# A change to a kernel

A Trainium2 kernel in raw Bass. Each change is traced through the code before it is run; then its result is given, and at the end why.

## The inputs

From the reference program:

~~~python
D_MODEL = 1024
BATCH = 1
SEQ = 1024
DEPTH = 2
CHUNK = 64
HEAD_DIM = 64
A_HEADS = 8
A_LEFT_CHUNKS = 8
A_BAND = (A_LEFT_CHUNKS + 1) * CHUNK
A_MAX_REL = 128
A_WIDTH = A_HEADS * HEAD_DIM
B_HEADS = 8
B_KV_HEADS = 2
B_WINDOW = 128
B_LEFT_CHUNKS = B_WINDOW // CHUNK - 1
B_BAND = (B_LEFT_CHUNKS + 1) * CHUNK
B_WIDTH = B_HEADS * HEAD_DIM
B_KV_WIDTH = B_KV_HEADS * HEAD_DIM
D_FF = ((8 * D_MODEL // 3 + 255) // 256) * 256
ROPE_THETA = 10000.0
EPS = 1e-6
NEG_INF = -1e30
IN_WIDTH = 3 * A_WIDTH + B_WIDTH + 2 * B_KV_WIDTH + 2 * D_MODEL
kernel_name = "hybrid_chunk_relbias_swa_sink_gated"
_drawn_inputs = setup_inputs
def setup_inputs(seed: int = 0) -> dict:
    key = jax.random.key(seed)
    ks = jax.random.split(key, 14)
    f32 = jnp.float32
    nrm = lambda k, shape, sc: jax.random.normal(k, shape, f32) * sc
    return {
        "x": nrm(ks[0], (BATCH, SEQ, D_MODEL), 1.0),
        "g_mix": 1.0 + nrm(ks[1], (DEPTH, D_MODEL), 0.02),
        "w_in": nrm(ks[2], (DEPTH, D_MODEL, IN_WIDTH), D_MODEL ** -0.5),
        "b_gate": nrm(ks[3], (DEPTH, 2 * D_MODEL), 0.01),
        "rel_table": nrm(ks[4], (DEPTH, 2 * A_MAX_REL + 1, A_HEADS), 0.5),
        "sinks": nrm(ks[5], (DEPTH, B_HEADS), 0.5),
        "w_branch_a": nrm(ks[6], (DEPTH, A_WIDTH, D_MODEL), A_WIDTH ** -0.5),
        "w_branch_b": nrm(ks[7], (DEPTH, B_WIDTH, D_MODEL), B_WIDTH ** -0.5),
        "w_out": nrm(ks[8], (DEPTH, D_MODEL, D_MODEL), D_MODEL ** -0.5),
        "g_ffn": 1.0 + nrm(ks[9], (DEPTH, D_MODEL), 0.02),
        "w_gate_up": nrm(ks[10], (DEPTH, D_MODEL, 2 * D_FF), D_MODEL ** -0.5),
        "w_down": nrm(ks[11], (DEPTH, D_FF, D_MODEL), D_FF ** -0.5),
        "g_final": 1.0 + nrm(ks[12], (D_MODEL,), 0.02),
    }
def setup_inputs(seed=0):
    import zlib
    import numpy as np
    out = dict(_drawn_inputs(seed))
    spreads = {}
    factors = {'g_mix': 8.0, 'b_gate': 8.0, 'sinks': 8.0, 'g_ffn': 2.674, 'g_final': 2.888}
    for name, (base, spread) in spreads.items():
        noise = np.random.default_rng([zlib.crc32(name.encode()), seed]).standard_normal(out[name].shape)
        drawn = base * np.exp(spread * noise) if base else spread * noise
        out[name] = __import__('jax').numpy.asarray(drawn.astype(out[name].dtype))
    for name, factor in factors.items():
        out[name] = (out[name] * factor).astype(out[name].dtype)
    return out
~~~

## The kernel

This version passes the check below. Parts that the changes do not touch are left out, as marked.

~~~python
from contextlib import ExitStack
import concourse.bass as bass
from concourse import mybir
F32 = mybir.dt.float32
F32R = mybir.dt.float32r
ALU = mybir.AluOpType
ACT = mybir.ActivationFunctionType
P = 128
SEQ = 1024
D = 1024
DEPTH = 2
KT = D // P
HALF = 512
NHALF = SEQ // HALF
CHUNK = 64
HD = 64
HEADS = 8
FIRST_PIECE = 2 * P
LAG = 4
NPROBS = 3
NSTAT = 8
GROUPS = 4
NBLK = SEQ // P
A_BLOCKS = 5
A_COLS = A_BLOCKS * P
# ... lines 26 to 28 left out
FF_TILES = D_FF // P
FF_A, FF_B = 6, 5
FF_PIECES = FF_TILES // (FF_A + FF_B)
XK = KT // 2
PAIRS = FF_TILES // 2
PRODUCTS = 7
# ... lines 35 to 41 left out
UP_ORDER = tuple((q, i) for i in UP_FIRST for q in range(2)) + tuple((q, i) for q in range(2, FF_TILES) for i in range(PRODUCTS))
# ... lines 43 to 47 left out
RING_USES = tuple(len(range(r, STEPS, RING_STEPS)) for r in range(RING_STEPS))
OUT_PARTS = ((0, 0, 4), (0, 4, 8), (1, 0, 3), (1, 3, 6), (1, 6, 8))
EPS = 1e-6
NEG = -1e30
PROJ_TILES = 2 + 4 * GROUPS
# ... lines 53 to 78 stand in the diff
    return i % 2, i // 2
def bank_of_half(hh):
    return hh % 4 if hh < HEAD_HALVES else hh % 2
def h_slot(k):
    return (k + XK) % KT
def up_place(q, i):
    return 2 * UP_FIRST.index(i) + q if q < 2 else PRODUCTS * q + i
def take_place(q, i):
    j = UP_TAKES.index(i)
# ... lines 88 to 104 left out
def build(nc, x_t, w_lin, w_gu, w_dn_a, w_dn_b, gains, gate_bias, rel, sink_in, rope_in, consts_in, out_t):
    ctx = ExitStack()
    with ctx:
        def sem(name):
            return ctx.enter_context(nc.semaphore(name))
        KB = 1024
        arena = ctx.enter_context(nc.sbuf_tensor("arena", [P, 207 * 256 + 128], F32))
        base = 16512
        def at(name, shape, dtype, offset):
            return nc.alloc_sbuf_tensor_at(name, shape, dtype, offset=base + offset)
        H, X, R = 0, 64 * KB, 96 * KB
        RING, TAB = R + 72 * KB, R + 96 * KB
        h_hi = at("h_hi", [P, KT, SEQ], F32R, H)
# ... lines 118 to 139 stand in the diff
        op_at = [KB * k for k in (0, 16, 32, 144, 128, 112, 96)]
        op_hi = [at(f"op_hi{i}", [P, XK, HALF], F32R, op_at[i]) for i in range(PRODUCTS)]
# ... lines 142 to 148 left out
        first_sum, second_sum, third_sum = (at(n, [P, HALF], F32, TAB + 2 * KB * i)
                                            for i, n in enumerate(("first_sum", "second_sum", "third_sum")))
        ff_block = [at(f"ff_block{i}", [P, HALF], F32, (TAB + 6 * KB, X, X + 2 * KB, X + 4 * KB)[i]) for i in range(4)]
# ... lines 152 to 169 left out
        rope = at("rope", [P, 2, SEQ], F32, TAB)
# ... lines 171 to 182 left out
        def bank(b):
            return ps[:, b, :]
# ... lines 185 to 190 left out
        v_ps = bank(7)
# ... lines 192 to 201 left out
        tile_used = sem("tile_used")
        proj_done = sem("proj_done")
# ... lines 204 to 210 stand in the diff
        rope_step = sem("rope_step")
        rope_ready = sem("rope_ready")
        v_staged = sem("v_staged")
        v_turned = sem("v_turned")
        v_ready = sem("v_ready")
        rel_loaded = sem("rel_loaded")
        masks_made = sem("masks_made")
        scores_done = sem("scores_done")
        scores_free = sem("scores_free")
        sink_max = sem("sink_max")
        max_ready = sem("max_ready")
        turned = sem("turned")
        turned_ready = sem("turned_ready")
        head_done = sem("head_done")
# ... lines 225 to 227 left out
        total_ready = sem("total_ready")
# ... lines 229 to 236 left out
        rstd_ready = sem("rstd_ready")
# ... lines 238 to 309 left out
        def _(sp):
            sp.dma_start(gain[:, :, :], gains).then_inc(gain_loaded, 16)
            def load(slot, src, t):
                sp.wait_ge(tile_ready, t + 1)
                kt = src.shape[1] // P
                sp.dma_start(w_raw[slot][:, 0:kt, :].rearrange("p k n -> p (k n)"), src).then_inc(tile_loaded[slot], 16)
# ... lines 316 to 334 left out
            def load_dn(L, i, pr):
                piece, half = ((0, 0), (0, 1), (1, 0), (1, 1))[i]
                whole, k = (w_dn_a, pr) if pr < FF_A else (w_dn_b, pr - FF_A)
                first = (L * FF_PIECES + piece) * KT + half * XK
                src = whole[bass.ds(first, XK)][:, :, k * P:(k + 1) * P].rearrange("m p n -> p m n")
# ... lines 340 to 346 left out
            def load_act(L, st):
                i, pr = divmod(st, PAIRS)
                wait_apart(sp, ff_kept[i], 16 * (L * PAIRS + pr + 1))
                if st < RING_STEPS:
                    sp.wait_ge(up_split, (L + 1) * UP_STEPS)
                else:
                    sp.wait_ge(step_done, L * STEPS + st - RING_STEPS + 1)
                sp.dma_start(act_raw[st % RING_STEPS][:, :], ff_dram[i, pr]).then_inc(act_loaded[st % RING_STEPS], 16)
            def load_x(L, k, half):
                if k == 0 and half == 0:
                    for kept in x_kept:
                        wait_apart(sp, kept, 32 * (L + 1))
                    for kept in x_kept_late:
                        wait_apart(sp, kept, 16 * (L + 1))
                    for kept in ff_kept:
                        wait_apart(sp, kept, 16 * PAIRS * (L + 1))
# ... lines 363 to 369 stand in the diff
                    load(n % 2, w_lin[L * LIN_TILES + LIN_TILES - KT + OUT_ORDER[n]], L * TILES + LIN_TILES - KT + n)
                load_up(L, 0)
# ... lines 372 to 418 left out
        def _(pe):
# ... lines 420 to 427 left out
            def tokens(half):
                return slice(half * HALF, (half + 1) * HALF)
# ... lines 430 to 445 left out
            def last_columns(half):
                if half == 0:
                    pe.wait_ge(last_added, 3 * XK)
                    pe.wait_ge(x_new, 8 * DEPTH + 4)
                    for b in range(XK):
                        mm = pe.matmul(bank(5)[:, b:b + 1], last_sum[:, b * P:(b + 1) * P], ones[:, :], start=True, stop=True)
                else:
                    pe.wait_ge(rstd_ready, 2 * DEPTH + 1)
                    for part in range(XK + 1):
                        if part > 0:
                            pe.wait_ge(last_squared, 3 * XK + part)
                        src = last_sum[:, HALF:SEQ] if part == 0 else last_sq[part + 1][:, :]
                        for b in range(XK):
                            mm = pe.matmul(bank(XK + b)[:, 0:1], src[:, b * P:(b + 1) * P], ones[:, :], start=part == 0, stop=part == XK)
                mm.then_inc(col_done, 1)
            def last_spread(half):
                pe.wait_ge(rstd_col_ready, 2 * DEPTH + half + 1)
                for b in range(XK):
                    mm = pe.matmul(bank(6 + half)[:, b * P:(b + 1) * P], rstd_col[:, XK * half + b:XK * half + b + 1].to_broadcast([P, P]),
                                   ident[:, :], start=True, stop=True)
                mm.then_inc(rstd_done, 1)
            def emptied(L, hh):
                kind, _, _, n = kind_of_half(hh)
                if kind in ("qa", "ka"):
                    pe.wait_ge(plain_staged, L * PLAINS + n + 1)
                elif kind in ("va", "vb"):
                    pe.wait_ge(v_staged, L * VALUES + n + 1)
                else:
                    pe.wait_ge(rope_step, 2 * (L * ROPES + n) + 1)
            def proj_step(L, hh, k):
                t, half = divmod(hh, NHALF)
                b, slot = bank_of_half(hh), t % 2
                if k == 0:
# ... lines 479 to 485 stand in the diff
                    pe.wait_ge(x_new, 8 * L + 5 + hh)
                j = TILE_ORDER[k]
                mm = three(bank(b), slot, j, h_hi[:, h_slot(j), tokens(half)], h_lo[:, h_slot(j), tokens(half)], k == 0, k == KT - 1,
                           (hh, k) == (2, KT - LAG) or half == 0 and k == 0 and hh != 2)
                if k == KT - 1:
                    mm.then_inc(proj_done, 1)
            def turn_values(L, hh):
                _, _, half, n = kind_of_half(hh)
                pe.wait_ge(v_staged, L * VALUES + n + 1)
                if n > 0:
                    pe.wait_ge(v_ready, L * VALUES + n)
                for j in range(4):
                    mm = pe.transpose(v_ps[:, j * P:(j + 1) * P], stage[:, j * P:(j + 1) * P], ident[:, :])
# ... lines 499 to 524 stand in the diff
                pe.wait_ge(softened, L * UNITS + u + 1)
                if u > 0:
# ... lines 527 to 529 left out
                nb = key_blocks(mixer, p)
                first = 0 if mixer == "A" else 2 - nb
                for j in range(nb):
                    mm = pe.transpose(t_ps[:, j * P:(j + 1) * P], probs[u % NPROBS][:, (first + j) * P:(first + j + 1) * P],
                                      ident[:, :])
                mm.then_inc(turned, 1)
# ... lines 536 to 544 stand in the diff
                    mm = pe.matmul(o_ps, probs_t[u % 2][:, j * P:(j + 1) * P], v[:, p + 1 - nb + j, e * HD:(e + 1) * HD],
                                   start=(j == 0), stop=(j == nb - 1))
                mm.then_inc(head_done, 1)
            def turn_pair(L, u):
# ... lines 549 to 553 left out
                pe.transpose(p_ps, o_tok[:, u // 2 % 2, :], ident[:, :]).then_inc(pair_turned, 1)
            def gate_step(L, i, k):
                which, half = divmod(i, 2)
                if k == 0:
                    if half == 0:
                        pe.wait_ge(tile_ready, L * TILES + PROJ_TILES + which + 3)
                    if i < 2:
                        emptied(L, PROJ_HALVES - 2 + i)
                    else:
                        pe.wait_ge(logit_ready, L * 4 * KT + i - 1)
                mm = three(bank(i % 2), which, k, h_hi[:, h_slot(k), tokens(half)], h_lo[:, h_slot(k), tokens(half)], k == 0, k == KT - 1,
                           half == 0 and k == 0)
# ... lines 566 to 572 stand in the diff
                        proj_step(L, 1, k)
                    if k == KT:
                        sum_columns(2 * L)
                    if k >= LAG:
                        proj_step(L, 2, k - LAG)
                        proj_step(L, 3, k - LAG)
                    if k == KT + 1:
                        spread_rstd(2 * L)
# ... lines 581 to 613 stand in the diff
                    for half in range(NHALF):
                        pe.wait_ge(logit_ready, L * 4 * KT + 4 * n + 2 * half + which - 3)
                        for k in range(KT):
                            mm = three(bank(2 * which + half), (slot + which) % 2, k, h_hi[:, h_slot(k), tokens(half)],
                                       h_lo[:, h_slot(k), tokens(half)], k == 0, k == KT - 1, half == 0 and k == 0)
                        mm.then_inc(gate_done, 1)
            def branches(L, n, t, slot):
                pe.wait_ge(o_ready, (L + 1) * KT)
                pe.wait_ge(tile_ready, t + 3)
                for half in range(NHALF):
                    pe.wait_ge(mix_ready, L * NHALF * KT + NHALF * n + half + 1)
                    for which in range(2):
                        for k in range(KT // 2):
                            mm = three(bank(4 + 2 * half + which), slot, 4 * which + k, o_hi[:, 4 * which + k, tokens(half)],
# ... lines 628 to 630 left out
            def project_out(L, n, s, first):
                pe.wait_ge(tile_ready, L * TILES + PROJ_TILES + 3 * KT + n + 3)
                for half in range(NHALF):
                    pe.wait_ge(x_mid, L * NHALF * KT + NHALF * n + half + 1)
                    for k in range(KT):
                        if first:
                            pe.wait_ge(m_ready, L * MIX_PARTS + k + 1 + (half if k == KT - 1 else 0))
                        mm = three(bank(2 * s + half), s, k, o_hi[:, k, tokens(half)], o_lo[:, k, tokens(half)],
# ... lines 639 to 719 left out
        def _(act):
            def tokens(half):
                return slice(half * HALF, (half + 1) * HALF)
# ... lines 723 to 729 left out
            def take_tile(n, i, total):
# ... lines 731 to 735 left out
                if i == KT - 1:
                    act.activation(h_hi[:, h_slot(k), :], x_sb[:, k, :], ACT.Copy, scale=gain_of(n, k)).then_inc(h_hi_ready, 1)
            def rms(n):
                act.wait_ge(col_done, n + 1)
                act.activation(rms_col[:, :], bank(5)[:, 0:NBLK], ACT.Sqrt, bias=eps[:, :], scale=1.0 / D).then_inc(rms_ready, 1)
            def take_rstd(n):
                act.wait_ge(rstd_done, n + 1)
                act.activation(rstd[:, :], flat[:, 6 * HALF:8 * HALF], ACT.Copy).then_inc(rstd_ready, 1)
            def load_rel(L, g):
                for e in range(2):
                    for r in range(2):
                        rows, cols = slice(r * 64, r * 64 + 64), slice(r * 64, r * 64 + 9 * CHUNK)
                        act.dma_start(rel_sb[rows, e, cols], rel[L * HEADS + 2 * g + e, rows, cols]).then_inc(rel_loaded, 16)
# ... lines 749 to 800 stand in the diff
                act.wait_ge(max_ready, L * UNITS + u + 1)
                st = stat[:, u % NSTAT, :]
                buf = probs[u % NPROBS]
                if mixer == "B":
                    act.activation(st[:, 4:5], st[:, 2:3], ACT.Exp)
                act.activation(buf[:, c0:c1], buf[:, c0:c1], ACT.Exp, bias=st[:, 1:2], accum_out=st[:, 3:4]).then_inc(softened, 1)
            def take_turned(L, u):
                mixer, _, _, p = unit(u)
                cols = key_blocks(mixer, p) * P
                act.wait_ge(turned, L * UNITS + u + 1)
                if u >= 2:
                    act.wait_ge(head_done, L * UNITS + u - 1)
                act.activation(probs_t[u % 2][:, 0:cols], t_ps[:, 0:cols], ACT.Copy).then_inc(turned_ready, 1)
            def take_pair(L, u):
                mixer, g, _, p = unit(u)
                act.wait_ge(pair_turned, L * (UNITS // 2) + u // 2 + 1)
                if u == 1:
                    act.wait_ge(x_saved, 16 * (L + 1))
# ... lines 819 to 832 stand in the diff
                        take_turned(L, s - 2)
                    if s >= 4 and s % 2 == 1:
# ... lines 835 to 853 stand in the diff
                    act.activation(o_hi[:, j, :], x_sb[:, j, :], ACT.Copy).then_inc(o_hi_ready, 1)
            def open_gates(L, n):
# ... lines 856 to 860 left out
            def collect(L, pos):
                k = OUT_ORDER[pos]
                act.wait_ge(x_mid, L * NHALF * KT + NHALF * (pos + 1) + 4)
# ... lines 864 to 872 left out
            def scale_late(L, i):
                cols = slice(0, SEQ) if i == 0 else tokens(i - 1)
# ... lines 875 to 1078 left out
        def _(dve):
            def tokens(half):
                return slice(half * HALF, (half + 1) * HALF)
# ... lines 1082 to 1100 left out
            def add_squares(total, first):
# ... lines 1102 to 1104 left out
                else:
                    dve.wait_ge(sum_ready, total + 1)
                    dve.tensor_tensor(sumsq[:, :], sumsq[:, :], squares[:, :], ALU.add).then_inc(sum_ready, 1)
# ... lines 1108 to 1110 left out
            def prepare(L):
                for e in range(2):
                    dve.memset(rel_sb[0:64, e, 9 * CHUNK:A_COLS], NEG)
                    last = dve.memset(rel_sb[64:128, e, 0:CHUNK], NEG)
                last.then_inc(masks_made, 1)
                dve.wait_ge(masks_made, L + 1)
            def take_half(L, hh):
                kind, g, half, n = kind_of_half(hh)
# ... lines 1119 to 1168 stand in the diff
                    dve.tensor_tensor(rope[:, i, :], rope[:, i, :], rstd[:, :], ALU.mult).then_inc(rope_scaled, 1)
                dve.wait_ge(rope_scaled, 2 * (L + 1))
            def row_max(L, u):
                mixer, g, e, p = unit(u)
                c0, c1 = score_columns(mixer, p)
                if mixer == "A":
                    if u % UNITS_PER_GROUP == 0:
                        dve.wait_ge(rel_loaded, (L * GROUPS + g + 1) * 64)
# ... lines 1177 to 1181 left out
                if u >= NPROBS:
                    dve.wait_ge(turned, L * UNITS + u - NPROBS + 1)
                if c0 % P:
                    dve.memset(buf[:, 0:c0], 0.0)
                wait_apart(dve, scores_done, L * UNITS + u + 1)
                dve.tensor_tensor_reduce(buf[:, c0:c1], s_ps(c1 - c0), bias, 1.0, -3e38,
                                         ALU.add, ALU.max, st[:, 0:1]).then_inc(scores_free, 1)
                dve.wait_ge(scores_free, L * UNITS + u + 2)
                if mixer == "A":
                    dve.tensor_scalar(st[:, 1:2], st[:, 0:1], -1.0, None, ALU.mult).then_inc(max_ready, 1)
# ... lines 1192 to 1198 stand in the diff
                st = stat[:, u % NSTAT, :]
                dve.wait_ge(softened, L * UNITS + u + 1)
                total = st[:, 3:4]
# ... lines 1202 to 1208 stand in the diff
                dve.wait_ge(head_done, L * UNITS + u + 1)
                dve.wait_ge(inverse_ready, L * UNITS + u + 1)
                if e == 0 and u >= 4:
                    dve.wait_ge(pair_turned, L * (UNITS // 2) + u // 2 - 1)
                dve.tensor_scalar(o_tok[:, u // 2 % 2, e * HD:(e + 1) * HD], o_ps, stat[:, u % NSTAT, 6:7], None,
                                  ALU.mult).then_inc(head_free, 1)
# ... lines 1215 to 1244 stand in the diff
                for j in range(KT):
                    dve.wait_ge(o_hi_ready, L * KT + j + 1)
                    dve.tensor_tensor(o_lo[:, j, :], x_sb[:, j, :], o_hi[:, j, :], ALU.subtract).then_inc(o_ready, 1)
            def mix_half(L, n, half, last=False):
                dve.wait_ge(branch_done, L * NHALF * KT + NHALF * n + half + 1)
                for which in range(2):
                    opened = 2 * which + half if last else 2 * half + which
                    dve.wait_ge(gate_ready, L * 4 * KT + 4 * n + opened + 1)
                    g = gated[:, which, half, :]
                    dve.tensor_tensor(g, g, bank(4 + 2 * half + which), ALU.mult).then_inc(branch_gated, 1)
                dve.wait_ge(branch_gated, 2 * (L * NHALF * KT + NHALF * n + half + 1))
# ... lines 1256 to 1610 left out
def kernel(x, g_mix, w_in, b_gate, rel_table, sinks, w_branch_a, w_branch_b, w_out, g_ffn, w_gate_up, w_down, g_final):
# ... lines 1612 to 1621 left out
    A, B = HEADS * HD, HEADS * HD
# ... lines 1623 to 1652 left out
    index = np.clip(np.arange(P)[:, None] + far - np.arange(A_COLS)[None, :], -128, 128) + 128
    rel = np.moveaxis(rel_table[:, index, :], 3, 1).reshape(DEPTH * HEADS, P, A_COLS)
    half = HD // 2
# ... lines 1656 to 1658 left out
    rope = np.stack([np.tile(cos, (4, 1)), np.concatenate([-sin, sin, -sin, sin])], axis=1).astype(np.float32)
# ... lines 1660 to 1677 left out
~~~

## The check

Each version is built for the chip and then run in the instruction-level simulator with its race detector on. The run must end, and the outputs must be finite and agree with the reference within bounds. A version can fail by a data race, a semaphore race, a deadlock, NaN or inf, wrong values, a read of memory that it has not written, or a refusal by the build. The simulator fills memory that was never written with NaN and refuses most reads of bytes that still belong to an earlier tile.

## Change 1, to the kernel above

~~~diff
--- before.py
+++ after.py
@@ -53,26 +53,46 @@
 LIN_TILES = PROJ_TILES + 3 * KT + KT
 TILES = LIN_TILES
 PROJ_HALVES = NHALF * PROJ_TILES
-HEAD_HALVES = NHALF * 6
+HEAD_HALVES = NHALF * 3
 UNITS_PER_GROUP = 4 * NBLK
 UNITS = GROUPS * UNITS_PER_GROUP
-GATE_START = UNITS - 4 * KT
+PHASE = UNITS_PER_GROUP // 2
+PHASES = 2 * GROUPS
+GATE_START = UNITS - PHASE
+PROJ = (("qa", 0), ("ka", 0), ("va", 0), ("kb", 0), ("qb", 0), ("vb", 0)) + tuple(
+    kind for g in range(1, GROUPS) for kind in (("qa", g), ("ka", g), ("va", g), ("qb", g)))
+PROJ_CLASS = {"qa": "plain", "ka": "plain", "va": "value", "vb": "value", "kb": "rope", "qb": "rope"}
 ROPES = NHALF * (1 + GROUPS)
 VALUES = NHALF * (1 + GROUPS)
 PLAINS = NHALF * 2 * GROUPS
 MIX_PARTS = KT - 1 + NHALF
+def lin_place(t):
+    kind, g = PROJ[t]
+    if g == 0:
+        return ("qa", "ka", "kb", "vb", "qb", "va").index(kind)
+    return 2 + 4 * g + ("qa", "ka", "qb", "va").index(kind)
 def kind_of_half(hh):
     t, half = divmod(hh, NHALF)
-    if t in (2, 3):
-        return ("kb", "vb")[t - 2], 0, half, half
-    g, k = divmod(t if t < 2 else t - 2, 4)
-    if k < 2:
-        return ("qa", "ka")[k], g, half, 4 * g + 2 * k + half
-    return ("qb", "va")[k - 2], g, half, NHALF * (1 + g) + half
+    kind, g = PROJ[t]
+    n = NHALF * sum(PROJ_CLASS[k] == PROJ_CLASS[kind] for k, _ in PROJ[:t]) + half
+    return kind, g, half, n
+def proj_steps(s):
+    phase, r = divmod(s, PHASE)
+    if phase >= PHASES - 1:
+        return []
+    rate = 1 if phase % 2 == 0 and phase > 0 else 3
+    first = HEAD_HALVES + (6 * ((phase + 1) // 2) + 2 * (max(phase - 1, 0) // 2) if phase else 0)
+    return [(first + (rate * r + j) // KT, (rate * r + j) % KT) for j in range(rate)]
+PROJ_END = {HEAD_HALVES - 2: -2, HEAD_HALVES - 1: -1}
+PROJ_END.update({hh: s for s in range(UNITS) for hh, k in proj_steps(s) if k == KT - 1})
+def halves_at(s, *kinds):
+    return [hh for hh, end in PROJ_END.items() if end == s and kind_of_half(hh)[0] in kinds]
 def unit(u):
     g, r = divmod(u, UNITS_PER_GROUP)
-    p, k = divmod(r, 4)
-    return "AB"[k // 2], g, k % 2, p
+    return "AB"[r // PHASE], g, r % 2, r % PHASE // 2
+def number_b(u):
+    g, r = divmod(u, UNITS_PER_GROUP)
+    return g * PHASE + r - PHASE + 1
 def gate_order(n, i):
     if isinstance(n, int) and n == KT - 1:
         return divmod(i, 2)
@@ -118,22 +138,22 @@
         h_lo = at("h_lo", [P, KT, SEQ], F32R, H + 32 * KB)
         x_sb = at("x_sb", [P, KT, SEQ], F32, X)
         x_dram = nc.dram_tensor("x_saved", (P, KT, SEQ), F32, kind="Internal").ap()
-        qa_hi = [at(f"qa_hi{i}", [P, SEQ], F32R, R + 64 * KB * (1 - i)) for i in range(2)]
-        qa_lo = [at(f"qa_lo{i}", [P, SEQ], F32R, R + 64 * KB * (1 - i) + 4 * KB) for i in range(2)]
-        ka = [[at(f"ka{i}{e}", [P, SEQ], F32R, (X + 4 * KB * (GROUPS - 1 + GROUPS * e), R + 44 * KB + 512 + 4 * KB * e)[i])
-               for e in range(2)] for i in range(2)]
-        qa_twice = [at(f"qa_twice{i}", [P, P], F32R, R + 62 * KB + 768 + 512 * i) for i in range(2)]
-        qb = [at(f"qb{i}", [P, SEQ], F32, R + 8 * KB + 4 * KB * i) for i in range(2)]
-        kb = at("kb", [P, SEQ], F32, R + 16 * KB)
-        va = [at(f"va{i}", [P, NBLK, P], F32, R + 20 * KB + 4 * KB * i) for i in range(2)]
-        vb = at("vb", [P, NBLK, P], F32, R + 28 * KB)
+        qs = [at(f"qs{e}", [P, SEQ], F32R, (X + 4 * KB * (GROUPS - 1), R)[e]) for e in range(2)]
+        qbs = [at(f"qbs{e}", [P, SEQ], F32R, (X + 4 * KB * (2 * GROUPS - 1), R + 4 * KB)[e]) for e in range(2)]
+        kb_hi = [at(f"kb_hi{e}", [P, SEQ], F32R, R + 8 * KB + 4 * KB * e) for e in range(2)]
+        kb_lo = [at(f"kb_lo{e}", [P, SEQ], F32R, R + 16 * KB + 4 * KB * e) for e in range(2)]
+        vb = at("vb", [P, NBLK, P], F32, R + 24 * KB)
+        va = at("va", [P, NBLK, P], F32, R + 28 * KB)
         rel_sb = at("rel_sb", [P, 2, A_COLS], F32, R + 32 * KB)
         probs = [at(f"probs{i}", [P, A_COLS], F32, R + 37 * KB + 2560 * i) for i in range(NPROBS)]
+        ka_lo = [at(f"ka_lo{e}", [P, SEQ], F32R, R + 44 * KB + 512 + 4 * KB * e) for e in range(2)]
         probs_t = [at(f"probs_t{i}", [P, A_COLS], F32, R + 52 * KB + 512 + 2560 * i) for i in range(2)]
         stage = at("stage", [P, HALF], F32, R + 57 * KB + 512)
         swapped = at("swapped", [P, HALF], F32, R + 59 * KB + 512)
-        o_tok = at("o_tok", [P, 2, P], F32, R + 61 * KB + 512)
-        stat = at("stat", [P, NSTAT, 8], F32, R + 62 * KB + 512)
+        turning = at("turning", [P, HALF], F32, R + 61 * KB + 512)
+        stat = at("stat", [P, NSTAT, 8], F32, R + 63 * KB + 512)
+        ka_hi = [at(f"ka_hi{e}", [P, SEQ], F32R, R + 64 * KB + 4 * KB * e) for e in range(2)]
+        o_tok = at("o_tok", [P, 2, P], F32, TAB + 14592)
         o_hi = at("o_hi", [P, KT, SEQ], F32R, R)
         o_lo = at("o_lo", [P, KT, SEQ], F32R, R + 32 * KB)
         gated = at("gated", [P, 2, NHALF, HALF], F32, R + 64 * KB)
@@ -204,7 +224,10 @@
         plain_staged = sem("plain_staged")
         plain_hi_ready = sem("plain_hi_ready")
         plain_ready = sem("plain_ready")
-        twice_ready = sem("twice_ready")
+        ka_doubled = sem("ka_doubled")
+        kb_doubled = sem("kb_doubled")
+        rope_sum = sem("rope_sum")
+        rope_hi_ready = sem("rope_hi_ready")
         rope_swapped = sem("rope_swapped")
         rope_loaded = sem("rope_loaded")
         rope_scaled = sem("rope_scaled")
@@ -363,7 +386,9 @@
                 cols = slice(half * HALF, (half + 1) * HALF)
                 sp.dma_start(x_sb[:, k, cols], x_dram[:, k, cols]).then_inc(x_again, 16)
             for L in range(DEPTH):
-                with sp.Fori(0, (LIN_TILES - KT) // 2) as i:
+                for t in range(PROJ_TILES):
+                    load(t % 2, w_lin[L * LIN_TILES + lin_place(t)], L * TILES + t)
+                with sp.Fori(PROJ_TILES // 2, (LIN_TILES - KT) // 2) as i:
                     for s in range(2):
                         load(s, w_lin[L * LIN_TILES + 2 * i + s], L * TILES + 2 * i + s)
                 for n in range(KT):
@@ -479,7 +504,7 @@
                     if half == 0:
                         pe.wait_ge(tile_ready, L * TILES + t + 3)
                     if hh >= 4:
-                        emptied(L, hh - (4 if hh < HEAD_HALVES + 2 else 2))
+                        emptied(L, hh - (4 if hh < HEAD_HALVES else 2))
                 if hh == 0:
                     pe.wait_ge(h_ready, L * KT + k + 1)
                 if hh < 4 and k == 0:
@@ -499,26 +524,24 @@
                 mm.then_inc(v_turned, 1)
             def scores(L, u):
                 mixer, g, e, p = unit(u)
-                if u % UNITS_PER_GROUP == 0:
-                    pe.wait_ge(plain_ready, L * PLAINS + 4 * (g + 1))
-                if u % UNITS_PER_GROUP == 2:
-                    pe.wait_ge(rope_ready, L * ROPES + NHALF * (g + 2))
+                if mixer == "A":
+                    if u % PHASE in (0, PHASE // 2):
+                        pe.wait_ge(ka_doubled, L * NHALF * GROUPS + NHALF * g + p // 4 + 1)
+                    q, k_hi, k_lo = qs[e], ka_hi[e], ka_lo[e]
+                else:
+                    if u % PHASE in (0, PHASE // 2):
+                        pe.wait_ge(kb_doubled, NHALF * (L + 1))
+                        pe.wait_ge(rope_ready, L * ROPES + NHALF * (g + 1) + p // 4 + 1)
+                    q, k_hi, k_lo = qbs[e], kb_hi[e], kb_lo[e]
                 pe.wait_ge(scores_free, L * UNITS + u + 1)
-                rows = slice(e * HD, (e + 1) * HD)
                 c0, c1 = score_columns(mixer, p)
                 cols = c1 - c0
                 k0 = (p + 1) * P - cols
                 out = s_ps(cols)
                 queries = slice(p * P, (p + 1) * P)
-                if mixer == "A":
-                    pe.wait_ge(twice_ready, L * (UNITS // 2) + 2 * (u // 4) + u % 4 + 1)
-                    k = ka[g % 2][e]
-                    pieces = ((0, cols),) if cols <= HALF else ((0, FIRST_PIECE), (FIRST_PIECE, cols))
-                    for c, d in pieces:
-                        pe.matmul(out[:, c:d], qa_twice[u % 2][:, :], k[:, k0 + c:k0 + d], start=True, stop=False)
-                        mm = pe.matmul(out[:, c:d], qa_lo[g % 2][rows, queries], k[rows, k0 + c:k0 + d], start=False, stop=True)
-                else:
-                    mm = pe.matmul(out, qb[g % 2][rows, queries], kb[rows, k0:k0 + cols], start=True, stop=True)
+                for c, d in ((0, cols),) if cols <= HALF else ((0, FIRST_PIECE), (FIRST_PIECE, cols)):
+                    pe.matmul(out[:, c:d], q[:, queries], k_hi[:, k0 + c:k0 + d], start=True, stop=False)
+                    mm = pe.matmul(out[:, c:d], q[:, queries], k_lo[:, k0 + c:k0 + d], start=False, stop=True)
                 mm.then_inc(scores_done, 1)
             def turn(L, u):
                 mixer, g, e, p = unit(u)
@@ -536,9 +559,10 @@
             def weigh(L, u):
                 mixer, g, e, p = unit(u)
                 nb = key_blocks(mixer, p)
-                v = va[g % 2] if mixer == "A" else vb
-                if u % UNITS_PER_GROUP == 0:
-                    pe.wait_ge(v_ready, L * VALUES + NHALF * (g + 2))
+                v = va if mixer == "A" else vb
+                if u % PHASE in (0, PHASE // 2):
+                    t = PROJ.index(("va", g) if mixer == "A" else ("vb", 0))
+                    pe.wait_ge(v_ready, L * VALUES + kind_of_half(NHALF * t + p // 4)[3] + 1)
                 pe.wait_ge(turned_ready, L * UNITS + u + 1)
                 pe.wait_ge(head_free, L * UNITS + u + 1)
                 for j in range(nb):
@@ -566,7 +590,6 @@
                 if k == KT - 1:
                     mm.then_inc(gate_done, 1)
             def attention(L):
-                values = [hh for hh in range(PROJ_HALVES) if kind_of_half(hh)[0] in ("vb", "va")]
                 for k in range(KT + LAG):
                     if k < KT:
                         proj_step(L, 0, k)
@@ -581,33 +604,28 @@
                 for hh in range(4, HEAD_HALVES):
                     for k in range(KT):
                         proj_step(L, hh, k)
-                    if hh - 2 in values:
-                        turn_values(L, hh - 2)
-                turn_values(L, HEAD_HALVES - 2)
+                emptied(L, 2)
+                emptied(L, 3)
                 for s in range(UNITS + 4):
-                    g, r = divmod(s, UNITS_PER_GROUP)
-                    ahead = g < GROUPS - 1
-                    hh = HEAD_HALVES + 8 * g + r // 4
-                    if 0 < s < UNITS:
+                    if s < UNITS:
                         scores(L, s)
-                    if ahead:
-                        proj_step(L, hh, 2 * (r % 4))
-                    if s == 0:
-                        emptied(L, HEAD_HALVES - 2)
-                        emptied(L, HEAD_HALVES - 1)
-                        scores(L, s)
+                    steps = proj_steps(s)
+                    for hh, k in steps[:1]:
+                        proj_step(L, hh, k)
                     if s >= 4 and s % 2 == 1 and s - 4 < UNITS:
                         turn_pair(L, s - 4)
-                    if GATE_START <= s < GATE_START + 4 * KT:
-                        gate_step(L, *divmod(s - GATE_START, KT))
+                    if GATE_START <= s < UNITS:
+                        gate_step(L, *divmod(2 * (s - GATE_START), KT))
                     if 2 <= s < UNITS + 2:
                         turn(L, s - 2)
                     if 3 <= s < UNITS + 3:
                         weigh(L, s - 3)
-                    if ahead:
-                        proj_step(L, hh, 2 * (r % 4) + 1)
-                    if s % 4 == 1 and HEAD_HALVES + s // 4 - 1 in values:
-                        turn_values(L, HEAD_HALVES + s // 4 - 1)
+                    for hh, k in steps[1:]:
+                        proj_step(L, hh, k)
+                    if GATE_START <= s < UNITS:
+                        gate_step(L, *divmod(2 * (s - GATE_START) + 1, KT))
+                    for hh in halves_at(s - 2, "va", "vb"):
+                        turn_values(L, hh)
             def gates(L, n, t, slot):
                 for which in range(2):
                     pe.wait_ge(tile_ready, t + which + 3)
@@ -749,52 +767,64 @@
             def raise_half(L, hh):
                 kind, g, half, n = kind_of_half(hh)
                 cols = slice(half * HALF, (half + 1) * HALF)
-                if kind in ("qa", "ka"):
-                    act.wait_ge(plain_staged, L * PLAINS + n + 1)
-                    if g >= 2 and half == 0:
-                        act.wait_ge(head_done, L * UNITS + (g - 1) * UNITS_PER_GROUP)
-                if kind == "qa":
-                    act.activation(qa_hi[g % 2][:, cols], stage[:, :], ACT.Copy).then_inc(plain_hi_ready, 1)
-                if kind == "ka":
+                act.wait_ge(plain_staged, L * PLAINS + n + 1)
+                if kind == "qa" and half == 0:
                     if g == 0:
                         act.wait_ge(x_saved, 16 * (L + 1))
-                    for e in range(2):
-                        rows = slice(e * HD, (e + 1) * HD)
-                        op = act.activation(ka[g % 2][e][rows, cols], stage[rows, :], ACT.Copy)
-                    op.then_inc(plain_hi_ready, 1)
-            def double_queries(L, u):
-                mixer, g, e, p = unit(u)
-                if mixer == "A":
-                    act.wait_ge(plain_ready, L * PLAINS + 4 * g + p // 4 + 1)
-                    if u >= 4:
-                        act.wait_ge(scores_done, L * UNITS + u - 3)
-                    for r in range(2):
-                        op = act.activation(qa_twice[u % 2][r * HD:(r + 1) * HD, :],
-                                            qa_hi[g % 2][e * HD:(e + 1) * HD, p * P:(p + 1) * P], ACT.Copy)
-                    op.then_inc(twice_ready, 1)
-            def swap_half(L, hh, quads=range(4)):
+                    else:
+                        act.wait_ge(scores_done, L * UNITS + (g - 1) * UNITS_PER_GROUP + PHASE)
+                for e in range(2):
+                    rows, others = slice(e * HD, (e + 1) * HD), slice((1 - e) * HD, (2 - e) * HD)
+                    if kind == "qa":
+                        op = act.activation(qs[e][rows, cols], stage[rows, :], ACT.Copy)
+                    else:
+                        act.activation(ka_hi[e][rows, cols], stage[rows, :], ACT.Copy)
+                        op = act.activation(ka_hi[e][others, cols], stage[rows, :], ACT.Copy)
+                op.then_inc(plain_hi_ready, 1)
+            def double_keys(L, hh):
                 kind, g, half, n = kind_of_half(hh)
-                if kind in ("kb", "qb"):
-                    act.wait_ge(proj_done, L * PROJ_HALVES + hh + 1)
-                    if n > 0:
-                        act.wait_ge(rope_ready, L * ROPES + n)
+                cols = slice(half * HALF, (half + 1) * HALF)
+                if kind == "ka":
+                    act.wait_ge(plain_ready, L * PLAINS + n + 1)
+                else:
+                    act.wait_ge(rope_ready, L * ROPES + n + 1)
+                for e in range(2):
+                    rows, others = slice(e * HD, (e + 1) * HD), slice((1 - e) * HD, (2 - e) * HD)
+                    k = (ka_lo if kind == "ka" else kb_lo)[e]
+                    op = act.activation(k[others, cols], k[rows, cols], ACT.Copy)
+                op.then_inc(ka_doubled if kind == "ka" else kb_doubled, 1)
+            def raise_turned(L, hh):
+                kind, g, half, n = kind_of_half(hh)
+                cols = slice(half * HALF, (half + 1) * HALF)
+                act.wait_ge(rope_sum, L * ROPES + n + 1)
+                if kind == "qb" and g > 0 and half == 0:
+                    act.wait_ge(scores_done, L * UNITS + g * UNITS_PER_GROUP)
+                for e in range(2):
+                    rows, others = slice(e * HD, (e + 1) * HD), slice((1 - e) * HD, (2 - e) * HD)
+                    if kind == "qb":
+                        op = act.activation(qbs[e][rows, cols], turning[rows, :], ACT.Copy)
                     else:
-                        act.wait_ge(rstd_ready, 2 * L + 1)
-                    src = bank(bank_of_half(hh))
-                    for quad in quads:
-                        other = quad ^ 1
-                        op = act.activation(swapped[32 * quad:32 * quad + 32, :], src[32 * other:32 * other + 32, :], ACT.Copy)
-                    if quads[-1] == 3:
-                        op.then_inc(rope_swapped, 1)
+                        act.activation(kb_hi[e][rows, cols], turning[rows, :], ACT.Copy)
+                        op = act.activation(kb_hi[e][others, cols], turning[rows, :], ACT.Copy)
+                op.then_inc(rope_hi_ready, 1)
+            def swap_half(L, hh):
+                kind, g, half, n = kind_of_half(hh)
+                act.wait_ge(proj_done, L * PROJ_HALVES + hh + 1)
+                if n > 0:
+                    act.wait_ge(rope_sum, L * ROPES + n)
+                src = bank(bank_of_half(hh))
+                for quad in range(4):
+                    other = quad ^ 1
+                    op = act.activation(swapped[32 * quad:32 * quad + 32, :], src[32 * other:32 * other + 32, :], ACT.Copy)
+                op.then_inc(rope_swapped, 1)
             def take_values(L, hh):
                 kind, g, half, n = kind_of_half(hh)
-                if kind in ("va", "vb"):
-                    act.wait_ge(v_turned, L * VALUES + n + 1)
-                    if g >= 2 and half == 0:
-                        act.wait_ge(head_done, L * UNITS + (g - 1) * UNITS_PER_GROUP)
-                    v = vb if kind == "vb" else va[g % 2]
-                    act.activation(v[:, 4 * half:4 * half + 4, :], v_ps.rearrange("p (b d) -> p b d", d=P),
-                                   ACT.Copy).then_inc(v_ready, 1)
+                act.wait_ge(v_turned, L * VALUES + n + 1)
+                if kind == "va" and g > 0 and half == 0:
+                    act.wait_ge(head_done, L * UNITS + (g - 1) * UNITS_PER_GROUP + PHASE)
+                v = vb if kind == "vb" else va
+                act.activation(v[:, 4 * half:4 * half + 4, :], v_ps.rearrange("p (b d) -> p b d", d=P),
+                               ACT.Copy).then_inc(v_ready, 1)
             def soften(L, u):
                 mixer, g, e, p = unit(u)
                 c0, c1 = score_columns(mixer, p)
@@ -819,14 +849,11 @@
                 tile = g + (GROUPS if mixer == "B" else 0)
                 act.activation(x_sb[:, tile, p * P:(p + 1) * P], p_ps, ACT.Copy).then_inc(pair_ready, 1)
             def attention(L):
-                for hh in range(HEAD_HALVES):
+                for hh in range(4):
                     raise_half(L, hh)
-                    swap_half(L, hh)
-                    if hh >= 2:
-                        take_values(L, hh - 2)
-                take_values(L, HEAD_HALVES - 2)
-                for u in range(2):
-                    double_queries(L, u)
+                    if hh > 2:
+                        double_keys(L, hh - 1)
+                double_keys(L, 3)
                 for s in range(UNITS + 4):
                     g, r = divmod(s, UNITS_PER_GROUP)
                     if 2 <= s < UNITS + 2:
@@ -835,19 +862,21 @@
                         take_pair(L, s - 4)
                     if s < UNITS:
                         soften(L, s)
-                    if r == UNITS_PER_GROUP - 2 and g < GROUPS - 1:
-                        act.wait_ge(scores_free, L * UNITS + s + 1)
+                    if r == PHASE + 1 and g < GROUPS - 1:
+                        act.wait_ge(scores_free, L * UNITS + s)
                         load_rel(L, g + 1)
-                    hh = HEAD_HALVES + s // 4 - 1
-                    if s + 2 < UNITS:
-                        double_queries(L, s + 2)
-                    if s >= 4 and s % 4 == 1 and hh < PROJ_HALVES:
+                    for hh in halves_at(s - 1, "qa", "ka"):
                         raise_half(L, hh)
-                        swap_half(L, hh, (0, 1))
-                    if s >= 4 and s % 4 == 2 and hh < PROJ_HALVES:
-                        swap_half(L, hh, (2, 3))
-                    if s % 4 == 2 and hh < PROJ_HALVES:
+                    for hh in halves_at(s - 2, "ka"):
+                        double_keys(L, hh)
+                    for hh in halves_at(s - 3, "va", "vb"):
                         take_values(L, hh)
+                    for hh in halves_at(s - 1, "kb", "qb"):
+                        swap_half(L, hh)
+                    for hh in halves_at(s - 2, "kb", "qb"):
+                        raise_turned(L, hh)
+                    for hh in halves_at(s - 3, "kb"):
+                        double_keys(L, hh)
             def split_o(L):
                 act.wait_ge(pair_ready, (L + 1) * (UNITS // 2))
                 for j in range(KT):
@@ -1119,50 +1148,48 @@
                 src, r = bank(bank_of_half(hh)), rstd[:, tokens(half)]
                 if hh == 0:
                     dve.wait_ge(rstd_ready, 2 * L + 1)
-                if g >= 2 and half == 0 and kind == "qb":
-                    dve.wait_ge(head_done, L * UNITS + (g - 1) * UNITS_PER_GROUP)
-                if kind in ("kb", "qb"):
+                if PROJ_CLASS[kind] == "rope":
                     dve.wait_ge(rope_swapped, L * ROPES + n + 1)
-                else:
-                    dve.wait_ge(proj_done, L * PROJ_HALVES + hh + 1)
-                if kind in ("qa", "ka", "va", "vb"):
-                    plains = n if kind in ("qa", "ka") else 4 * (g + 1)
-                    values = n if kind in ("va", "vb") else NHALF * (1 + g) if g else 0
-                    if plains:
-                        dve.wait_ge(plain_ready, L * PLAINS + plains)
-                    if values:
-                        dve.wait_ge(v_turned, L * VALUES + values)
-                    scale = HD ** -0.5 if kind == "qa" else 1.0
-                    dve.scalar_tensor_tensor(stage[:, :], src, scale, r, ALU.mult, ALU.mult) \
-                       .then_inc(v_staged if kind in ("va", "vb") else plain_staged, 1)
-                else:
-                    dve.scalar_tensor_tensor((kb if kind == "kb" else qb[g % 2])[:, tokens(half)], src,
-                                             1.0 if kind == "kb" else HD ** -0.5, rope[:, 0, tokens(half)],
+                    if n > 0:
+                        dve.wait_ge(rope_ready, L * ROPES + n)
+                    dve.scalar_tensor_tensor(turning[:, :], src, 1.0 if kind == "kb" else HD ** -0.5, rope[:, 0, tokens(half)],
                                              ALU.mult, ALU.mult).then_inc(rope_step, 1)
+                    return
+                dve.wait_ge(proj_done, L * PROJ_HALVES + hh + 1)
+                staged = [kind_of_half(h) for h in range(hh) if PROJ_CLASS[kind_of_half(h)[0]] != "rope"]
+                if staged:
+                    last, _, _, m = staged[-1]
+                    if PROJ_CLASS[last] == "plain":
+                        dve.wait_ge(plain_ready, L * PLAINS + m + 1)
+                    else:
+                        dve.wait_ge(v_turned, L * VALUES + m + 1)
+                dve.scalar_tensor_tensor(stage[:, :], src, HD ** -0.5 if kind == "qa" else 1.0, r, ALU.mult, ALU.mult) \
+                   .then_inc(v_staged if PROJ_CLASS[kind] == "value" else plain_staged, 1)
             def lower_half(L, hh):
                 kind, g, half, n = kind_of_half(hh)
-                if kind in ("qa", "ka"):
+                turned = PROJ_CLASS[kind] == "rope"
+                if turned:
+                    dve.wait_ge(rope_hi_ready, L * ROPES + n + 1)
+                else:
                     dve.wait_ge(plain_hi_ready, L * PLAINS + n + 1)
-                if kind == "qa":
-                    dve.tensor_tensor(qa_lo[g % 2][:, tokens(half)], stage[:, :], qa_hi[g % 2][:, tokens(half)],
-                                      ALU.subtract).then_inc(plain_ready, 1)
-                if kind == "ka":
-                    for e in range(2):
-                        rows, others = slice(e * HD, (e + 1) * HD), slice((1 - e) * HD, (2 - e) * HD)
-                        k = ka[g % 2][e]
-                        op = dve.tensor_tensor(k[others, tokens(half)], stage[rows, :], k[rows, tokens(half)], ALU.subtract)
-                    op.then_inc(plain_ready, 1)
+                src = turning if turned else stage
+                for e in range(2):
+                    rows, others = slice(e * HD, (e + 1) * HD), slice((1 - e) * HD, (2 - e) * HD)
+                    if kind in ("qa", "qb"):
+                        q = (qbs if turned else qs)[e]
+                        op = dve.tensor_tensor(q[others, tokens(half)], src[rows, :], q[rows, tokens(half)], ALU.subtract)
+                    else:
+                        hi, lo = ((kb_hi, kb_lo) if turned else (ka_hi, ka_lo))
+                        op = dve.tensor_tensor(lo[e][rows, tokens(half)], src[rows, :], hi[e][rows, tokens(half)], ALU.subtract)
+                op.then_inc(rope_ready if turned else plain_ready, 1)
             def turn_half(L, hh):
                 kind, g, half, n = kind_of_half(hh)
-                if kind in ("kb", "qb"):
-                    dve.scalar_tensor_tensor(swapped[:, :], swapped[:, :], 1.0 if kind == "kb" else HD ** -0.5,
-                                             rope[:, 1, tokens(half)], ALU.mult, ALU.mult).then_inc(rope_step, 1)
+                dve.scalar_tensor_tensor(swapped[:, :], swapped[:, :], 1.0 if kind == "kb" else HD ** -0.5,
+                                         rope[:, 1, tokens(half)], ALU.mult, ALU.mult).then_inc(rope_step, 1)
             def add_half(L, hh):
                 kind, g, half, n = kind_of_half(hh)
-                if kind in ("kb", "qb"):
-                    dst = (kb if kind == "kb" else qb[g % 2])[:, tokens(half)]
-                    dve.wait_ge(rope_step, 2 * (L * ROPES + n + 1))
-                    dve.tensor_tensor(dst, dst, swapped[:, :], ALU.add).then_inc(rope_ready, 1)
+                dve.wait_ge(rope_step, 2 * (L * ROPES + n + 1))
+                dve.tensor_tensor(turning[:, :], turning[:, :], swapped[:, :], ALU.add).then_inc(rope_sum, 1)
             def scale_rope(L):
                 dve.wait_ge(rope_loaded, 16 * (L + 1))
                 for i in range(2):
@@ -1192,7 +1219,7 @@
                 else:
                     sink = sinks[:, bass.ds(L * HEADS + g + GROUPS * e, 1)]
                     dve.tensor_scalar(st[:, 1:2], st[:, 0:1], sink, -1.0, ALU.max, ALU.mult).then_inc(sink_max, 1)
-                    dve.wait_ge(sink_max, L * (UNITS // 2) + 2 * (u // 4) + u % 4 - 1)
+                    dve.wait_ge(sink_max, L * (UNITS // 2) + number_b(u))
                     dve.tensor_tensor(st[:, 2:3], sink, st[:, 1:2], ALU.add).then_inc(max_ready, 1)
             def invert(L, u):
                 mixer, g, e, p = unit(u)
@@ -1202,7 +1229,7 @@
                 if mixer == "B":
                     total = st[:, 5:6]
                     dve.tensor_tensor(total, st[:, 3:4], st[:, 4:5], ALU.add).then_inc(total_ready, 1)
-                    dve.wait_ge(total_ready, L * (UNITS // 2) + 2 * (u // 4) + u % 4 - 1)
+                    dve.wait_ge(total_ready, L * (UNITS // 2) + number_b(u))
                 dve.reciprocal(st[:, 6:7], total).then_inc(inverse_ready, 1)
             def take_head(L, u):
                 mixer, g, e, p = unit(u)
@@ -1215,30 +1242,32 @@
             def scale_logit(L, n, b, which, half):
                 dve.tensor_tensor(gated[:, which, half, :], bank(b), rstd[:, tokens(half)], ALU.mult).then_inc(logit_ready, 1)
             def attention(L):
-                for hh in range(HEAD_HALVES):
-                    if hh == 4:
-                        scale_rope(L)
+                for hh in range(HEAD_HALVES - 1):
                     take_half(L, hh)
-                    lower_half(L, hh)
-                    turn_half(L, hh)
-                    add_half(L, hh)
+                    if hh < 4:
+                        lower_half(L, hh)
                 for s in range(UNITS + 5):
-                    hh = HEAD_HALVES + s // 4 - 1
-                    if s >= 4 and hh < PROJ_HALVES:
-                        if s % 4 == (3 if kind_of_half(hh)[0] == "qb" else 0):
-                            take_half(L, hh)
-                        if s % 4 == 3:
-                            lower_half(L, hh)
-                    if s >= 8 and s % 4 < 2 and hh <= PROJ_HALVES:
-                        (turn_half, add_half)[s % 4](L, hh - 1)
+                    for hh in halves_at(s - 1, "qa", "ka", "va", "vb"):
+                        take_half(L, hh)
                     if s < UNITS:
                         row_max(L, s)
+                    if s == 1:
+                        scale_rope(L)
                     if 1 <= s <= UNITS:
                         invert(L, s - 1)
                     if 3 <= s < UNITS + 3:
                         take_head(L, s - 3)
-                    i, r = divmod(s - GATE_START - KT, KT)
-                    if i >= 0 and r == 0:
+                    for hh in halves_at(s - 2, "qa", "ka"):
+                        lower_half(L, hh)
+                    for hh in halves_at(s - 3, "kb", "qb"):
+                        lower_half(L, hh)
+                    for hh in halves_at(s - 2, "kb", "qb"):
+                        take_half(L, hh)
+                        turn_half(L, hh)
+                        add_half(L, hh)
+                    i, r = divmod(s - GATE_START, PHASE // 4)
+                    if 0 < i <= 4 and r == 0:
+                        i -= 1
                         dve.wait_ge(gate_done, L * 4 * KT + i + 1)
                         scale_logit(L, 0, i % 2, *divmod(i, 2))
             def split_o(L):
~~~

### Trace

1. Hunks in order.
- Constants: HEAD_HALVES 12 to 6; PHASE=16, PHASES=8, UNITS=128; GATE_START 96 to 112; new PROJ order, `lin_place`, `proj_steps`, `PROJ_END`, `halves_at`; `unit` runs 16 A units, then 16 B.
- Buffers: `qs`, `qbs`, `kb_hi/lo`, `ka_hi/lo`, single `va`, `turning`; `o_tok` to TAB+14592.
- Semaphores: `twice_ready` out; `ka_doubled`, `kb_doubled`, `rope_sum`, `rope_hi_ready` in.
- SP: loads by `lin_place`.
- PE: `emptied` distance, `scores`, `weigh`, `attention`.
- ACT: `raise_half`, `double_keys`, `raise_turned`, `swap_half`, `take_values`, `attention`.
- DVE: `take_half`, `lower_half`, `turn_half`, `add_half`, the `number_b` counts, `attention`.

2. Projection schedule. PROJ has 6+12=18 tiles, matching PROJ_TILES=18, so 36 halves. Phase 0: rate 3 over 16 steps gives 48 products, 6 halves, hh 6..11. Phase 1: rate 3, first=6+6=12, hh 12..17. Phase 2: rate 1, first=6+6+2*(1//2). The expression `2 * (max(phase - 1, 0) // 2)` is 0 at phase 2, `6*(3//2)`=6, so first=12. Phase 1 gives `6*(2//2)`=6, first=12 as well, and this needs the rate: `rate = 1 if phase % 2 == 0 and phase > 0 else 3`. Phase 1 (odd) is 3, hh 12..17; phase 2 would start at 12 again. Precedence must be read again.

3. Correction: `2 * (max(phase - 1, 0) // 2)` and `(phase + 1) // 2`. Phase 1: 6*1+0=6, first=HEAD_HALVES+6=12, hh 12..17. Phase 2: (3)//2=1 gives 6, and 1//2=0, so first=12, hh 12,13. The trailing `if phase else 0` covers phase 0: first=6. Phase 3: 6*2+2*(2//2)=14, first=20. Totals if each counted: phase 0 does 6, phase 1 does 6, so phase 2 should start at 18. By the formula it starts at 12. This contradicts coverage: is hh 18,19 ever done?4. Running the formula over all phases against the halves already done (6+6+2+6+2+6+2=30):

| Phase | Formula offset | Halves done before | First hh given |
|---|---|---|---|
| 1 | 6*1+0 = 6 | 6 | 12 |
| 2 | 6*(3//2)+2*(1//2) = 6 | 12 | 12 |
| 3 | 6*2+2*1 = 14 | 14 | 20 |
| 4 | 6*2+2*1 = 14 | 20 | 20 |
| 5 | 6*3+2*2 = 22 | 22 | 28 |
| 6 | 6*3+2*2 = 22 | 28 | 28 |

Odd phases agree. Even phases after 0 repeat the two halves that opened the previous phase. So hh 18,19 (`qb` of group 1), 26,27 and 34,35 are never projected, and hh 12,13 (`qa` of group 1) are listed twice.

5. Effect on `PROJ_END`. `PROJ_END.update({hh: s for s in range(UNITS) ...})` keeps the last s for a repeated key. For hh 12, phase 1 gives s=18 (product 7 is r=2), then phase 2 with rate 1 gives s=32+7=39, which wins. Similarly hh 13 moves from 21 to 47. Every consumer uses `halves_at`, so DVE takes hh 12 at s=40, not 19.

6. Does the head run before that point? Halves 0..3 are `qa`, `ka`. DVE's prologue takes hh 0..4 and lowers 0..3; ACT raises 0..3 and doubles 2,3 with `plain_ready` at 3 and 4. Hence `plain_staged`=4 and `ka_doubled`=2. `scores(0)` needs `ka_doubled` 1 and is satisfied. hh 5 (`va`) is taken at DVE s=0 after `v_turned` 1, which PE raises at s=0 by `halves_at(-2)`. PE's `turn_values(5)` at s=1 needs `v_ready` 1, from ACT's `take_values(4)` at its s=1 after `soften(1)`, whose scores PE has already issued. The prologue closes.

7. Phase 0, middle trip: hh 6 (`kb`) ends at s=2. ACT swaps it at s=3; DVE scales, turns and adds at s=4, with `scale_rope` done at s=1. ACT `raise_turned` at s=4 waits for `rope_sum` 1, DVE lowers at s=5, ACT doubles at s=5. PE hh 8 (product 16, s=5) needs `emptied(6)`, `rope_step` 1, which DVE gives at s=4 after `row_max(4)`; `scores(4)` precedes it on PE. No cycle. hh 8 ends at s=7 and is taken at s=9; hh 10 starts at s=10. Group 0's keys and queries are ready before `scores(16)`.

8. Phase 1, first trip. hh 12 starts at s=16 and needs `emptied(10)`: hh 10 is `vb` with n=2, so `v_staged` 3, given at DVE s=14. hh 13 starts with product 8 at s=18 and needs `emptied(11)`, `v_staged` 4, given at DVE s=16. After hh 13 (s=21, product 15), `proj_done` is 14.

9. Question: who frees the bank for hh 14? Product 16 falls at s=21, j=1. `proj_step` with k == 0 calls `emptied(L, hh - 2)`, so hh 12. Its kind is `qa`, n = 4 (after `qa0`, `ka0`), so the wait is `pe.wait_ge(plain_staged, 5)` in layer 0. The only increment of `plain_staged` is DVE's `scalar_tensor_tensor` in `take_half` for a `qa` or `ka` half. Four have occurred. The next in DVE's order is hh 14, whose end stays s=23, at DVE s=24; hh 12 follows at s=40.

10. Can DVE reach s=24? `row_max(22)` waits for `scores_done` 23. PE has issued `scores(0..21)`, so `scores_done` is at most 22, and PE stands in s=21 at the `plain_staged` wait. DVE stops at s=22. Even past that, `take_half(14)` waits for `proj_done` 15, while hh 14 itself stands behind PE's wait. ACT stops in `soften(22)` on `max_ready` 23. SP cannot raise `plain_staged`. PE and DVE wait on each other on every schedule, and ACT stands behind them.

11. Remaining places. `number_b(u)`: u=16 gives 0+16-16+1=1; u=48 gives 16+1=17, the right count. `o_tok`: TAB is 192 KiB; 14592+1024=15616 bytes against an arena end 15872 bytes past TAB, so it fits; other tenants of TAB stand in lines left out. `turning` ends at R+63.5 KiB where `stat` begins, 256 bytes, under `ka_hi` at R+64 KiB.

12. `lower_half` operands: both inputs, `src[rows]` and `q[rows]`, start on the same partition (0 or 64), so the Trainium skill's warning on VectorE inputs in different quadrants does not apply. ACT moves rows between partition halves, as the earlier `swapped` copies did.

13. Ranking. The missing `qb` halves would also starve `scores(48)` on `rope_ready`, yet that lies later than s=21. The wait on `plain_staged` 5 is met first and is independent of timing. No earlier unordered access was found in the printed lines; aliases in left-out lines stay open. The forecast is a deadlock in layer 0, with PE at hh 14.

Verdict before the run: it deadlocks (chance of passing: 3 in 100).

### Result

The version deadlocked.

~~~text
DeadlockException: Deadlock detected!
simulate(): machine quiescent with 27 timeline(s) still parked — deadlock:
  core 0 I-16392: parked on SemWait { wait: SyncWait { sync_type: semaphore, id: 146, ant_name: Some("turned"), wait_mode: sem_ge_imm, wait_value: Some(21), wait_reg: None }, receive_overhead_ns: 4 }
  core 0 I-1639: parked on SemWait { wait: SyncWait { sync_type: semaphore, id: 123, ant_name: Some("tile_used"), wait_mode: sem_ge_reg, wait_value: None, wait_reg: Some("Pool_tmp_1636") }, receive_overhead_ns: 8 }
  core 0 I-20780: parked on SemWait { wait: SyncWait { sync_type: semaphore, id: 142, ant_name: Some("scores_done"), wait_mode: sem_ge_imm, wait_value: Some(23), wait_reg: None }, receive_overhead_ns: 11 }
  core 0 I-207: parked on SemWait { wait: SyncWait { sync_type: semaphore, id: 122, ant_name: Some("tile_ready"), wait_mode: sem_ge_imm, wait_value: Some(11), wait_reg: None }, receive_overhead_ns: 0 }
  core 0 I-2436: parked on SemWait { wait: SyncWait { sync_type: semaphore, id: 125, ant_name: Some("plain_staged"), wait_mode: sem_ge_imm, wait_value: Some(5), wait_reg: None }, receive_overhead_ns: 29 }
[cut]
~~~

## Trying a fix

Steps 4, 5 and 9 found it: `first` repeats hh 12 in phase 2, so `PROJ_END` delays its take. The parked `plain_staged` 5 is PE's wait before hh 14; `scores_done` 23 is DVE's in `row_max(22)`. Even phases need offsets 12, 20, 28.

~~~diff
--- before.py
+++ after.py
@@ -82,5 +82,5 @@
         return []
     rate = 1 if phase % 2 == 0 and phase > 0 else 3
-    first = HEAD_HALVES + (6 * ((phase + 1) // 2) + 2 * (max(phase - 1, 0) // 2) if phase else 0)
+    first = HEAD_HALVES + (6 * (phase // 2 + 1) + 2 * (max(phase - 1, 0) // 2) if phase else 0)
     return [(first + (rate * r + j) // KT, (rate * r + j) % KT) for j in range(rate)]
 PROJ_END = {HEAD_HALVES - 2: -2, HEAD_HALVES - 1: -1}
~~~

Offsets become 0, 6, 12, 14, 20, 22, 28, covering hh 6 to 35 once. DVE takes hh 12 at s=19, before PE needs it at s=21; hh 18 and 19 meet `rope_ready` 5 and 6 before units 48 and 56. Gates also follow the last `qb` half. Hidden risks are aliases in left-out lines, especially beside `o_tok` in TAB, and layer 1 ordering; these weigh moderately. Chance of passing: 77 in 100.

The patched version passed the check.

The run confirms the patched offsets in both layers, under the check only; the patched version was not run on a chip. The patch cures the fault: each half from 6 to 35 is now projected once, at the rates the change chose. It adds no wait and gives up no overlap or part of the change. The one formula feeds PE, ACT and DVE, so the printed code shows no other place to mend.

## Why change 1 failed

The rule, from the code, is that a wait needs an increment that does not stand behind it. Before the change, PE took its half from `HEAD_HALVES + 8 * g + r // 4`, and ACT and DVE took theirs from `HEAD_HALVES + s // 4 - 1`: each half came once, in order, and was staged soon after its last product. A chip would be harmed too (not run): the Trainium skill's page on debugging hangs lists unsatisfiable semaphore waits as a cause of kernel hangs.

The trace in hindsight. The forecast was right, and for the right cause. Steps 4, 5 and 9 decided it.

Step 10 has one false statement: "ACT stops in `soften(22)` on `max_ready` 23". In ACT's loop `take_turned(L, s - 2)` comes before `soften(L, s)`, so at s=22 it stops first on `turned` 21. The cycle is unaffected. Step 12 also compares wrongly, without effect on the forecast: the `swapped` copies exchange blocks of 32 rows (`quad ^ 1`) within a half of 64, and the earlier ACT copies that crossed halves were those in `double_queries`.

The second fault named in step 13, `qb` halves never projected, comes from the same formula and is absent from the patched version. Step 11 leaves other tenants of TAB to left-out lines; the patched version's pass settles the doubt for the check only.

To carry over. When a closed formula places work by phase, tabulate it for every phase against the running total of the rates, then see which entry a dictionary built from it keeps for a repeated key and which wait hangs on that entry.
